# Two transformer layers with several attention branches, convolution and gated feed-forward

A Trainium2 kernel in Tile, and a series of changes to it. Each change is traced through the code, then its result is given.

`build` runs twice: a recording pass collects the order of the weight units, and the real pass streams them by that order. SP loads each unit into a `raw` tile (some into slots of tag `g`), ACT and DVE split it into a high and a low part in `whi`/`wlo` tiles (or in slots of tag `g`), and the PE multiplies the parts into eight PSUM banks of tag `ps`. For hidden units 5 to 20 of each layer `seven` replaces eight block products by seven, using block sums that Pool prepares in DRAM tiles `sums` with accumulating DMAs. `boundary` closes each half of a layer: it runs and normalises the output projection, adds the residual and, where a `head` follows, normalises and transposes for it. Dependences between tiles and the release of slots order the engines, and `manual_schedule` holds chosen engines to program order.

## The inputs

The reference program's inputs, by name, type and shape:

~~~text
x: float32 [1, 512, 1024]
norm_mix_pre: float32 [2, 1024]
norm_mix_post: float32 [2, 1024]
norm_ffn_pre: float32 [2, 1024]
norm_ffn_post: float32 [2, 1024]
w_in: float32 [2, 1024, 3608]
nsa_cmp_pos: float32 [2, 2, 32, 64]
nsa_cmp_w1: float32 [2, 2, 2048, 256]
nsa_cmp_w2: float32 [2, 2, 256, 64]
swa_sinks: float32 [2, 8]
conv_w: float32 [2, 31, 512]
conv_b: float32 [2, 512]
conv_ln_g: float32 [2, 512]
conv_ln_b: float32 [2, 512]
pool_w: float32 [2, 4, 128, 128]
pool_scale: float32 [2, 512]
w_branch: float32 [2, 4, 512, 1024]
w_gate: float32 [2, 1024, 4096]
w_o: float32 [2, 1024, 1024]
ffn_w_up: float32 [2, 1024, 5632]
ffn_conv_w: float32 [2, 3, 5632]
ffn_conv_b: float32 [2, 5632]
ffn_w_down: float32 [2, 2816, 1024]
~~~

## The kernel

This version passes the check below. Parts that the changes do not touch are left out, as marked.

~~~python
from collections import deque
from contextlib import ExitStack
import numpy as np
import concourse.bass as bass
import concourse.tile as tile
from concourse import mybir
F32 = mybir.dt.float32
F32R = mybir.dt.float32r
AF = mybir.ActivationFunctionType
ALU = mybir.AluOpType
AX = mybir.AxisListType
PSUM = bass.MemoryType.PSUM
DRAM = bass.MemoryType.DRAM
L = 2
D = 1024
S = 512
DFF = 2816
NP_ = DFF // 128
EPS = 1e-6
BIG = 1e30
C_GELU = 0.7978845608028654
O_AKV = 512
O_AG = 1280
O_DQ = 1304
O_DKV = 1816
O_B = 2072
O_C = 3096
WMAX = 1024
def place(k):
    if k[0] == "fs":
        return (16, 32, 32, 16)[k[2]]
    return 16 if k[0] in ("up", "pw", "wo", "dn") else 0
def unit_width(k):
    if k[0] == "fs":
        return (1024, 1024, 0, 0)[k[2]]
    return {"vt": 816, "w2": 640, "pw": 512, "up": 512}.get(k[0], 1024)
P_CW, P_CB, P_LG, P_LB, P_PS, P_FW, P_FB, P_POS, P_SK = 0, 124, 128, 132, 136, 140, 272, 316, 348
NPRM = 356
C_COS, C_SIN, C_CM, C_DM, C_CMP, C_RM, C_PT, C_BD, C_ID = 0, 512, 1024, 1536, 1792, 1920, 1924, 1988, 1992
NCST = 2120
NG = 60
NRAW = 5
NSPL = 4
MANUAL = {mybir.EngineType.SP, mybir.EngineType.Pool}
LT = 3
SCA = 2
SCD = 3
F_C = 2.5
F_T = 2.8
F_V = 1.6
Y_X = 2.0
Y_G = 6.0
Y_R = 3.0
Y_K = 6.0
T_R = 1.0
T_K = 3.0
T_A = 5.5
T_Q = 3.0
T_C = 5.0
W_LO = 0.22
SLACK = 0.9
SLACK0 = 0.6
SLACK2 = 1.5
MAXB = 1.5
SEVEN = set(range(5, NP_ - 1))
EVERY = 13.5
FROM = 80.0
H_2 = 1.0
H_T = 3.0
class Null:
    def __getattr__(self, n):
        return self
    def __call__(self, *a, **k):
        return self
    def __getitem__(self, i):
        return self
    def __enter__(self):
        return self
    def __exit__(self, *a):
        return False
def build(tc, x, wts, prm, gains, cst, out, order=None):
    nc = tc.nc
    recording = order is None
    order = [] if recording else order
    V, A, G, T, SP = nc.vector, nc.scalar, nc.gpsimd, nc.tensor, nc.sync
    with ExitStack() as ctx:
        pool = lambda name, bufs, **k: ctx.enter_context(tc.tile_pool(name=name, bufs=bufs, **k))
        pc = pool("cst", 1)
        pw = pool("w", 1)
        pm = pool("m", 1)
        pg = pool("g", 1)
        ps_ = pool("ps", 1, space=PSUM)
        pd = pool("dr", 1, space=DRAM)
        ctx.enter_context(tc.manual_schedule(engines=MANUAL))
        uid = [0]
        def nm(s):
            uid[0] += 1
            return f"{s}{uid[0]}"
        def slot(w=512, dt=F32, name="g"):
            return pg.tile([128, w], dt, tag="g", bufs=NG, name=nm(name))
        def small(w=8, name="sm"):
            return pg.tile([128, w], F32, tag="sm", bufs=32, name=nm(name))
        def bank(name="ps"):
            return ps_.tile([128, 512], F32, tag="ps", bufs=8, name=nm(name))
        def f(t):
            return t.bitcast(F32)
        def dram(src, offset, ap):
            return src if recording else bass.AP(tensor=src.tensor, offset=src.offset + offset, ap=ap)
        offs = []
        o = 0
        for _, k in order:
            offs.append(o)
            o += 128 * unit_width(k)
        pos = {"dma": 0, "spl": 0, "use": 0}
        raw, parts = {}, {}
        def w_early(i):
            if recording:
                return
            raw[i] = [slot(name="br") for _ in range(2)]
            for h in range(2):
                SP.dma_start(raw[i][h], dram(wts, offs[i] + h * 512, [[1024, 128], [1, 512]]))
        def w_dma():
            while pos["dma"] < len(order) and sum(not isinstance(r, list) for r in raw.values()) < NRAW:
                i = pos["dma"]
                w = unit_width(order[i][1])
                key = order[i][1]
                blk = lambda j, c: dram(wts, offs[j] + c, [[1024, 128], [1, 512]])
                if key[0] == "fs" and key[2]:
                    t = sums[order[i][0], key[1]]
                    if key[2] == 3:
                        raw[i] = [slot(name="rs")]
                        SP.dma_start(raw[i][0], t[:, 1536:2048])
                    else:
                        raw[i] = pw.tile([128, WMAX], F32, tag="raw", bufs=NRAW, name=nm("raw"))
                        if key[2] == 1:
                            SP.dma_start(raw[i], t[:, 0:1024])
                        else:
                            SP.dma_start(raw[i][:, 0:512], t[:, 1024:1536])
                            SP.dma_start(raw[i][:, 512:1024], blk(order.index((order[i][0], ("fs", key[1], 1))), 512))
                elif i not in raw and w:
                    raw[i] = pw.tile([128, WMAX], F32, tag="raw", bufs=NRAW, name=nm("raw"))
                    SP.dma_start(raw[i][:, :w], dram(wts, offs[i], [[w, 128], [1, w]]))
                pos["dma"] += 1
        sums, presum = {}, deque()
        def sum_up(l):
            if recording:
                return
            steps = {}
            for i, (ll, key) in enumerate(order):
                if ll != l or key[0] != "fs" or key[2]:
                    continue
                n = len([k for k in sums if k[0] == l])
                t = sums[l, key[1]] = pd.tile([128, 2048], F32, name=nm("sum"))
                b = lambda j, c, w=512: dram(wts, offs[j] + c, [[1024, 128], [1, w]])
                s2, s1, s3, s4 = (t[:, c:c + 512] for c in (0, 512, 1024, 1536))
                def copies(i=i, t=t, b=b, s1=s1, s2=s2):
                    SP.dma_start(s1, b(i + 1, 0))
                    SP.dma_start(s2, b(i, 0))
                    SP.dma_start(t[:, 1024:2048], b(i, 0, 1024))
                def one(i=i, b=b, s1=s1, s3=s3):
                    G.dma_start(s1, b(i + 1, 512), accum_op=ALU.add)
                    G.dma_start(s3, b(i + 1, 0), accum_op=ALU.add)
                def two(s1=s1, s2=s2):
                    G.dma_start(s2, s1, accum_op=ALU.add)
                def three(s2=s2, s4=s4):
                    G.dma_start(s4, s2, accum_op=ALU.add)
                for k, fn in ((0, copies), (5, one), (7, two), (9, three)):
                    steps.setdefault(n + k, []).append(fn)
            presum.extend(steps[k] for k in sorted(steps))
            credit_p[0] = -FROM
        credit_p = [0.0]
        def presums(us):
            credit_p[0] += us
            while presum and credit_p[0] >= EVERY:
                credit_p[0] -= EVERY
                for fn in presum.popleft():
                    fn()
        def split_tiles(i):
            ts = [pw.tile([128, WMAX + 128], F32R, tag=t, bufs=NSPL, name=nm(t)) for t in ("whi", "wlo")]
            return [t[:, place(order[i][1]):] for t in ts]
        def halves(i, *srcs):
            hi, lo = split_tiles(i)
            c = 0
            for s, n in srcs:
                A.activation(hi[:, c:c + n], s, AF.Copy)
                V.tensor_tensor(lo[:, c:c + n], s, f(hi[:, c:c + n]), op=ALU.subtract)
                c += n
            parts[i] = (hi, lo)
        def w_seven(i):
            r = raw.pop(i)
            halves(i, (r[0], 512) if isinstance(r, list) else (r, 1024))
        def w_split(q, roomy=False):
            if recording:
                return
            while pos["spl"] <= min(q, len(order) - 1):
                i = pos["spl"]
                w_dma()
                w = unit_width(order[i][1])
                if order[i][1][0] == "fs":
                    w_seven(i)
                    pos["spl"] += 1
                    w_dma()
                    continue
                r = raw.pop(i)
                if roomy:
                    hs, ls = [], []
                    for c in range(0, w, 512):
                        n = min(512, w - c)
                        hi, lo = slot(dt=F32R, name="bh"), slot(dt=F32R, name="bl")
                        src = r[c // 512] if isinstance(r, list) else r[:, c:c + n]
                        A.activation(hi[:, :n], src, AF.Copy)
                        V.tensor_tensor(lo[:, :n], src, f(hi[:, :n]), op=ALU.subtract)
                        hs.append(hi)
                        ls.append(lo)
                    parts[i] = (hs, ls)
                else:
                    hi, lo = split_tiles(i)
                    for c, s in ((0, r[0]), (512, r[1])) if isinstance(r, list) else ((0, r[:, :w]),):
                        n = 512 if isinstance(r, list) else w
                        A.activation(hi[:, c:c + n], s, AF.Copy)
                        V.tensor_tensor(lo[:, c:c + n], s, f(hi[:, c:c + n]), op=ALU.subtract)
                    parts[i] = (hi, lo)
                pos["spl"] += 1
                w_dma()
        def w_ahead(n=NSPL - 1):
            w_split(pos["use"] - 1 + n)
        def w_get(l, key):
            if recording:
                order.append((l, key))
                return nc, nc
            assert order[pos["use"]] == (l, key), (order[pos["use"]], key)
            w_split(pos["use"])
            p = parts.pop(pos["use"])
            pos["use"] += 1
            return p
        def wc(w, c, n=128):
            if isinstance(w, list):
                return w[c // 512][:, c % 512:c % 512 + n]
            return w[:, c:c + n]
        bg = deque()
        clk = {"pe": 0.0, "dve": 0.0, "slack": SLACK}
        def pe(us):
            clk["pe"] += us
        def dve(us):
            clk["dve"] = max(clk["dve"], clk["pe"]) + us
        def behind():
            return clk["dve"] - clk["pe"]
        due = []
        def later(us, fn):
            due.append([us, fn])
            due.sort(key=lambda e: e[0])
        def flush():
            while due:
                due.pop(0)[1]()
        def pump(us):
            for e in due:
                e[0] -= us
            while due and due[0][0] <= 0.0:
                due.pop(0)[1]()
            pe(us)
            presums(us)
            dve(W_LO * us)
            while bg and behind() < clk["slack"]:
                bg.popleft()()
        MM = 0.2133
        def mm(o, lhsT, rhs, start, stop, **kw):
            T.matmul(o, lhsT=lhsT, rhs=rhs, start=start, stop=stop, **kw)
        def t_group(ps, l, key, hi, lo):
            w, wl = w_get(l, key)
            n = len(hi)
            for kt in range(n):
                c = kt * 128
# ... lines 273 to 275 left out
                if kt == n // 2:
                    w_ahead()
                if kt % 2 == 1:
                    pump(6 * MM)
                    yield 6 * MM
        def proj(ps, l, key):
            return t_group(ps, l, key, [hT_hi[:, k, :] for k in range(8)], [hT_lo[:, k, :] for k in range(8)])
        def run(g):
            for _ in g:
                pass
        def hilo(src, scale=1.0, name="hl"):
            dve(0.62)
            hi = slot(dt=F32R, name=name + "h")
            lo = slot(dt=F32R, name=name + "l")
            if scale == 1.0:
                A.activation(hi, src, AF.Copy)
                V.tensor_tensor(lo, src, f(hi), op=ALU.subtract)
            else:
                A.activation(hi, src, AF.Copy, scale=scale)
                V.scalar_tensor_tensor(lo, src, scale, f(hi), op0=ALU.mult, op1=ALU.subtract)
            return hi, lo
        def load_gain(l, j):
            r = []
            for h in range(2):
                g = slot(name="gain")
                SP.dma_start(g, dram(gains, (l * 4 + j) * D + h * 512, [[0, 128], [1, 512]]))
                r.append(g)
            return r
        def load_x(src, t):
            hs = []
            for h in range(2):
                s = slot(name="xr")
                SP.dma_start(s, src[t * 128:(t + 1) * 128, h * 512:(h + 1) * 512])
                hs.append(s)
            return hs
        def rstd(a0, a1):
            v = small()
            V.tensor_scalar(v[:, 0:1], a0, EPS, a1, op0=ALU.add, op1=ALU.add)
            G.tensor_tensor(v[:, 1:2], v[:, 0:1], mhalf[:, 0:1], op=ALU.pow)
            return v[:, 1:2]
        def sumsq(src):
            j = slot(name="junk")
            a = small()
            A.activation(j, src, AF.Square, scale=1.0 / 32.0, accum_out=a[:, 0:1])
            return a[:, 0:1]
        class PreNorm:
            def __init__(self, gain):
                self.gain, self.sq, self.r, self.y = gain, {}, {}, {}
            def square(self, t, xs):
                self.sq[t] = (xs, [sumsq(xs[h]) for h in range(2)])
            def root(self, t):
                self.r[t] = rstd(*self.sq[t][1])
            def scale(self, t):
                xs = self.sq.pop(t)[0]
                self.y[t] = []
                for h in range(2):
                    o = slot(name="yn")
                    V.scalar_tensor_tensor(o, xs[h], self.r[t], self.gain[h], op0=ALU.mult, op1=ALU.mult)
                    self.y[t].append(o)
            def turn(self, *ts):
                bs = {}
                for t in ts:
                    y = self.y.pop(t)
                    for h in range(2):
                        bs[t, h] = bank("tr")
                        for k in range(4):
                            T.transpose(bs[t, h][:, k * 128:k * 128 + 128], y[h][:, k * 128:k * 128 + 128], ident)
                        bv = bs[t, h].rearrange("p (k t) -> p k t", k=4)
                        A.activation(hT_hi[:, h * 4:h * 4 + 4, t * 128:t * 128 + 128], bv, AF.Copy)
                for h in range(2):
                    for t in ts:
                        r = slice(h * 4, h * 4 + 4), slice(t * 128, t * 128 + 128)
                        bv = bs[t, h].rearrange("p (k t) -> p k t", k=4)
                        V.tensor_tensor(hT_lo[:, r[0], r[1]], bv, f(hT_hi[:, r[0], r[1]]), op=ALU.subtract)
        region = ExitStack()
        ffn_order = ExitStack()
        def in_order(*engines):
            region.enter_context(tc.manual_schedule(engines=set(engines)))
        E_A, E_V, E_T = mybir.EngineType.Activation, mybir.EngineType.DVE, mybir.EngineType.PE
        def head(l, keys, hooks):
            ws = [w_get(l, k) for k in keys]
            banks = [bank("hd") for _ in keys]
            for p in range(2):
                q = slice(p * 256, p * 256 + 256)
                for m, (w, wl) in enumerate(ws):
                    for kt in range(8):
                        c = kt * 128
                        mm(banks[m][:, q], wc(w, c), hT_hi[:, kt, q], kt == 0, False)
                        mm(banks[m][:, q], wc(wl, c), hT_hi[:, kt, q], False, False)
                    for kt in range(8):
                        mm(banks[m][:, q], wc(w, kt * 128), hT_lo[:, kt, q], False, kt == 7)
                        if kt == 0:
                            hooks.get(p * len(keys) + m + 0.5, lambda: None)()
                    hooks.get(p * len(keys) + m + 1.0, lambda: None)()
                    if p == 1 or m >= 2:
                        w_ahead()
            region.close()
            return banks
        def split_act(act, n):
            for kt in sorted(act)[:n]:
                if isinstance(act[kt][1], float):
                    act[kt] = hilo(act[kt][0], scale=act[kt][1], name="f")
        def boundary(l, name, act, nu, gp, gn, xsrc, store):
            last = gn is None
            TAIL = 4
            gpost = load_gain(l, gp)
            pre, yg, xn, r = {}, {}, {}, {}
            def one(hf, t, u, w, wl, k):
                kt = 2 * u + k
                hi, lo = act[kt]
                c = k * 512
                q = slice(t * 128, t * 128 + 128)
                mm(banks[t], hi[:, q], wc(w, c, 512), kt == 0, False)
                mm(banks[t], hi[:, q], wc(wl, c, 512), False, False)
                mm(banks[t], lo[:, q], wc(w, c, 512), False, kt == 2 * nu - 1)
            def w_tail():
                q = pos["use"] + TAIL - 1
                w_split(q - 1)
                w_split(q if last else q + 1, True)
            banks = [bank("tk") for _ in range(4)]
            for u in range(nu):
                split_act(act, 2 * u + 8)
                w, wl = w_get(l, (name, 0, u))
                if u < nu - 1:
                    for k in range(2):
                        for t in range(4):
                            one(0, t, u, w, wl, k)
                        if k == 0:
                            w_ahead()
                else:
                    for t in range(4):
                        for k in range(2):
                            one(0, t, u, w, wl, k)
                        if t == 1:
                            w_ahead()
                            if nu == TAIL:
                                w_tail()
# ... lines 413 to 416 left out
            xres = {t: load_x(xsrc, t) for t in range(2)}
            pn = None if last else PreNorm(load_gain(*gn))
            banks = [bank("tk") for _ in range(4)]
            for u in range(nu - TAIL):
                w, wl = w_get(l, (name, 1, u))
                for k in range(2):
                    for t in range(4):
                        one(1, t, u, w, wl, k)
                    if k == 0:
                        w_ahead()
                        if u == nu - TAIL - 1:
                            w_tail()
            tail = [(u, w_get(l, (name, 1, u))) for u in range(nu - TAIL, nu)]
            ffn_order.close()
            if not last:
                in_order(E_A, E_V, E_T)
                w_split(pos["use"] + 3, True)
            def a(t):
                s = sumsq(banks[t])
                o = slot(name="yg")
                V.tensor_tensor(o, banks[t], gpost[1], op=ALU.mult)
                yg[t] = (pre[t][0], o)
                r[t] = rstd(pre[t][1], s)
            def b(t):
                xn[t] = []
                for h in range(2):
                    o = slot(name="xn")
                    V.scalar_tensor_tensor(o, yg[t][h], r[t], xres[t][h], op0=ALU.mult, op1=ALU.add)
                    SP.dma_start(store[t * 128:(t + 1) * 128, h * 512:(h + 1) * 512], o)
                    xn[t].append(o)
                if t < 2:
                    xres[t + 2] = load_x(xsrc, t + 2)
                if not last:
                    pn.square(t, xn.pop(t))
            def some(t, units):
                for u, (w, wl) in units:
                    for k in range(2):
                        one(1, t, u, w, wl, k)
            for t in range(4):
                some(t, tail[:TAIL // 2])
                if not last:
                    if t >= 2:
                        pn.turn(t - 2)
# ... lines 460 to 462 left out
                a(t)
                if not last and t >= 1:
                    pn.scale(t - 1)
                b(t)
            if last:
                return None
            pn.root(3)
            pn.scale(3)
            return {H_2: lambda: pn.turn(2), H_T: lambda: pn.turn(3)}
        ident = pc.tile([128, 128], F32, name="ident")
        cs = pc.tile([128, NCST - 128], F32, name="cs")
        cos = cs[:, C_COS:C_COS + 512]
        sin = cs[:, C_SIN:C_SIN + 512]
        cm = cs[:, C_CM:C_CM + 512]
        dm = cs[:, C_DM:C_DM + 256]
        cmpm = cs[:, C_CMP:C_CMP + 128].rearrange("p (q n) -> p q n", q=4)
        rowm = cs[:, C_RM:C_RM + 4]
        ptab = cs[:, C_PT:C_PT + 64].rearrange("p (g n) -> p g n", g=4)
        bdm = cs[:, C_BD:C_BD + 4]
        mhalf = pm.tile([128, 16], F32, name="mhalf")
        G.memset(mhalf, -0.5)
        prm_tile = lambda: pc.tile([128, NPRM + 8], F32, tag="prm", bufs=1, name=nm("prm"))
        pr = prm_tile()
        hT_hi = pc.tile([128, 8, 512], F32R, name="hT_hi")
        hT_lo = pc.tile([128, 8, 512], F32R, name="hT_lo")
        scr = {}
        for l in range(L):
            scr[l, 0] = pd.tile([S, D], F32, name=f"scr{l}a")
            if l < L - 1:
                scr[l, 1] = pd.tile([S, D], F32, name=f"scr{l}b")
        def load_prm(l, t):
            SP.dma_start(t[:, :NPRM], prm[l])
            return t
        def rope(pa, pb, r, scale=1.0):
            a = slot(name="ra")
            b = slot(name="rb")
            A.activation(a, pa, AF.Copy, scale=scale)
            A.activation(b, pb, AF.Copy, scale=scale)
            r1, t1, r2, t2 = (slot(name="rt") for _ in range(4))
            dve(3.7)
# ... lines 503 to 505 left out
            V.tensor_tensor(t2, a, sin, op=ALU.mult)
            V.tensor_tensor(r1, r1, t1, op=ALU.subtract)
            V.tensor_tensor(r2, r2, t2, op=ALU.add)
            later(T_R, lambda: r.extend((hilo(r1), hilo(r2))))
            return a, b
        def stack(dst, row, src, srow):
            G.dma_start(f(dst[row:row + 32, :]), f(src[srow:srow + 32, :]))
        def stack_q(r1, r2, h):
            q = slot(dt=F32R, name="Q")
            for i, s in enumerate((r1[0], r2[0], r1[1], r2[1])):
                stack(q, 32 * i, s, 32 * h)
            return q
        def stack_k(r1, r2, p):
            ks = []
            for part in range(2):
                k = slot(dt=F32R, name="K")
                for i in range(2):
                    stack(k, 64 * i, r1[part], p)
                    stack(k, 64 * i + 32, r2[part], p)
                ks.append(k)
            return ks
        hooks = {}
        for l in range(L):
# ... lines 529 to 533 left out
            if l == 0:
                xs = [load_x(x, 0), load_x(x, 1)]
                gain = load_gain(0, 0)
                SP.dma_start(ident, cst[:, C_ID:])
                w_early(0)
                w_early(1)
                xs.append(load_x(x, 2))
                w_early(2)
                xs.append(load_x(x, 3))
                w_early(3)
                load_prm(0, pr)
                SP.dma_start(cs, cst[:, :C_ID])
                pn = PreNorm(gain)
                for t in range(2):
                    pn.square(t, xs[t])
                    pn.root(t)
                for t in range(2):
                    pn.scale(t)
                w_split(0, True)
                pn.turn(0, 1)
                w_split(1, True)
                pn.square(2, xs[2])
                pn.root(2)
                w_split(2, True)
                pn.scale(2)
                pn.square(3, xs[3])
                pn.root(3)
                w_split(3, True)
                pn.scale(3)
                hooks = {1.5: (lambda: pn.turn(2)), 2.5: (lambda: pn.turn(3))}
                xs = None
            nsink = small(name="nsink")
            V.tensor_scalar(nsink, pr[:, P_SK:P_SK + 8], -1.0, None, op0=ALU.mult)
            ka, kb, kcb, vcb = head(l, [("KA",), ("KB",), ("kc",), ("vc",)], hooks)
            hooks = {}
            sum_up(l)
            if not recording:
                for i, k in enumerate(order):
                    if k[0] == l and k[1][0] == "w1":
                        w_early(i)
            rk = []
            rope(ka, kb, rk)
            def stack_a(r, bi, g):
                K[bi, g] = stack_k(*r, (bi * 2 + g) * 32)
                done.add(("ka", bi, g))
            for j, (bi, g) in enumerate(((0, 0), (1, 0), (0, 1), (1, 1))):
                later(T_K + T_A * j, lambda r=rk, bi=bi, g=g: stack_a(r, bi, g))
            rk = None
            Fk = {}
            for kv, b in enumerate((kcb, vcb)):
                for g in range(2):
                    t = slot(name="F")
                    src = b[g * 64:g * 64 + 64, :]
                    A.activation(t[0:64, :], src, AF.Copy)
                    V.tensor_copy(t[64:128, 0:511], src[:, 1:512])
                    Fk[kv, g] = t
            def q_proj(name, g):
# ... lines 591 to 595 left out
                if name == "qa":
                    cmpq[g] = (hilo(a), hilo(b))
                    done.add(("cq", g))
                Q[name, g] = {}
                def put(h):
                    Q[name, g][h] = stack_q(*r, h)
                    done.add((name, g, h))
# ... lines 603 to 605 left out
            X = {(kv, jq): slot(dt=F32R, name="X") for kv in range(2) for jq in range(4)}
            def build_x(kv, g):
# ... lines 608 to 616 left out
                for jq in range(4):
                    d = X[kv, jq].rearrange("p (j c) -> p j c", c=128)
                    s = xv[:, jq * 4:jq * 4 + 4, :]
                    dh = d[:, :, g * 32:g * 32 + 32]
                    A.activation(dh, s, AF.Copy)
                    V.tensor_tensor(d[:, :, 64 + g * 32:96 + g * 32], s, f(dh), op=ALU.subtract)
            ga = slot(name="ga")
# ... lines 624 to 754 left out
                def parts_():
                    uC[i] = hilo(p)
                    done.add(("c", i))
                later(T_C, parts_)
            def c_mix():
# ... lines 760 to 771 left out
                yield 0.0
            def gates(n, first=False, last=False):
                oh = [O[n, k][0] for k in range(4)]
                ol = [O[n, k][1] for k in range(4)]
# ... lines 776 to 796 left out
                def first():
                    dve(0.35)
                    acc[i] = slot(name="acc")
                    V.tensor_scalar(acc[i], ct[i], w[:, 30:31], None, op0=ALU.mult)
                def tap(k):
                    dve(0.66)
                    V.scalar_tensor_tensor(acc[i][:, k:], ct[i][:, :512 - k], w[:, 30 - k:31 - k], acc[i][:, k:],
                                           op0=ALU.mult, op1=ALU.add)
                def fin():
                    dve(0.4)
                    del ct[i]
                    V.tensor_scalar(acc[i], acc[i], 0.5, pr[:, P_CB + i:P_CB + i + 1], op0=ALU.mult, op1=ALU.add)
                    done.add(("conv", i))
                bg.extend([first] + [lambda k=k: tap(k) for k in range(1, 31)] + [fin])
            def b_proj(i):
                pa = bank()
                yield from proj(pa, l, ("b", i))
                pg_ = bank()
                yield from proj(pg_, l, ("b", 4 + i))
                dve(0.66)
                th = slot(name="bth")
                A.activation(th, pg_, AF.Tanh, scale=0.5)
                ct[i] = slot(name="ct")
                V.scalar_tensor_tensor(ct[i], th, 1.0, pa, op0=ALU.add, op1=ALU.mult)
                conv_ops(i)
# ... lines 822 to 863 left out
                def parts_():
                    dve(1.24)
                    for r in (r1, r2):
                        hi, lo = slot(dt=F32R, name="kh"), slot(dt=F32R, name="kl")
                        A.activation(hi[0:64, :], r, AF.Copy)
                        V.tensor_tensor(lo[0:64, :], r, f(hi[0:64, :]), op=ALU.subtract)
                        hl.append((hi, lo))
                def put(g):
                    K[2, g] = stack_k(hl[0], hl[1], 32 * g)
                    done.add(("kd", g))
# ... lines 874 to 901 left out
            def cmp_norm(g):
                flush()
                dve(1.5)
                p, sm = pcT[g]
                p3 = p.rearrange("p (m n) -> p m n", n=32)
                V.tensor_reduce(sm, p3, AX.X, ALU.add)
                V.reciprocal(sm, sm)
                V.tensor_tensor(sm.rearrange("p (t h) -> p t h", t=4), sm.rearrange("p (t h) -> p t h", t=4),
                                gav[:, :, g * 4:g * 4 + 4], op=ALU.mult)
                V.tensor_tensor(p3, p3, sm[:, :, None].to_broadcast([128, 16, 32]), op=ALU.mult)
                pcT[g] = p
            def cmp_trans(g):
                pe(0.43)
                b = bank("cmpT")
                for t in range(4):
                    q = slice(t * 128, t * 128 + 128)
                    T.transpose(b[:, q], pcT[g][:, q], ident)
                pcT[g] = hilo(b, name="pcT")
            sm_state = {}
            def scale_p(p, r, on_act):
                if on_act:
                    A.activation(p, p, AF.Copy, scale=r)
                else:
                    V.tensor_scalar(p, p, r, None, op0=ALU.mult)
            def scores(u):
# ... lines 927 to 935 left out
                P = {3: p3, 2: p2[:, 0:384], 0: p2[:, 384:512], 1: p1[:, 0:256]}
                B = {3: b3, 2: b2[:, 0:384], 0: b2[:, 384:512], 1: b1[:, 0:256]}
                for i in (1, 2, 0, 3):
                    W = 128 * (i + 1)
# ... lines 940 to 947 left out
            def norm_p(u):
                dve(0.9)
                br, h = u
                P, sm = sm_state[u]
                V.reciprocal(sm[:, 0:4], sm[:, 0:4])
                V.tensor_tensor(sm[:, 0:4], sm[:, 0:4], gav[:, :, br * 8 + h], op=ALU.mult)
                for i in (3, 1, 2, 0):
                    scale_p(P[i], sm[:, i:i + 1], i >= SCA)
                sm_state[u] = P
            def trans(u):
                P = sm_state[u]
# ... lines 959 to 961 left out
                B = {0: ba, 1: bb[:, 0:384], 3: bb[:, 384:512], 2: bc[:, 0:256]}
# ... lines 963 to 974 left out
                def join():
                    dve(0.65)
                    tmp = slot(name="ot")
                    A.activation(tmp[0:64, :], b[64:128, :], AF.Copy)
                    k = n, h // 2
                    if h % 2 == 0:
                        ob[k] = slot(name="ob")
                    V.tensor_tensor(ob[k][(h % 2) * 64:(h % 2) * 64 + 64, :], b[0:64, :], tmp[0:64, :], op=ALU.add)
                def parts_():
                    O[n, h // 2] = hilo(ob.pop((n, h // 2)), name="oA")
                    if h == 7:
                        done.add(flag)
# ... lines 987 to 989 left out
            def vtile(br, g, j):
                return Vt[br][j // 2][:, j % 2, g, :]
            def pv(u):
                br, h = u
                g = h // 4
                PT = sm_state.pop(u)
# ... lines 996 to 1010 left out
            def d_scores(u):
# ... lines 1012 to 1020 left out
                P, B = {}, {}
# ... lines 1022 to 1037 left out
            def d_norm_p(u):
                dve(0.8)
                P, sm, es = sm_state[u]
                V.tensor_tensor(sm[:, 0:4], sm[:, 0:4], es[:, 0:4], op=ALU.add)
                V.reciprocal(sm[:, 0:4], sm[:, 0:4])
                for i in range(4):
                    scale_p(P[i], sm[:, i:i + 1], i >= SCD)
                sm_state[u] = P
            def d_trans(u):
                P = sm_state[u]
# ... lines 1048 to 1062 left out
            def d_pv(u):
                h = u[1]
                g = h // 4
                PT = sm_state.pop(u)
                b = bank("o")
                for j in range(4):
                    vs = vtile(2, g, j)
                    o = b[:, j * 128:min(512, j * 128 + 256)]
                    mm(o, vs, PT[j][0], j == 0, False, skip_group_check=True)
                    mm(o, vs, PT[j][1], False, j == 3, skip_group_check=True)
                pe(0.75)
                combine(3, h, b, "D")
            SC = {"cmp": lambda u: cmp_scores(u[1]), "d": d_scores}
            TR = {"cmp": lambda u: cmp_trans(u[1]), "d": d_trans}
            PV = {"cmp": lambda u: None, "d": d_pv}
            NP = {"cmp": lambda u: cmp_norm(u[1]), "d": d_norm_p}
# ... lines 1079 to 1159 left out
            for want in main_gen():
# ... lines 1161 to 1170 left out
                credit += want
                while (credit > 0 or behind() > MAXB) and state["alive"]:
                    r = step()
                    if r is None:
# ... lines 1175 to 1180 left out
            while presum:
                presums(EVERY)
            hooks = boundary(l, "wo", mhl, 4, 1, (l, 2), x if l == 0 else scr[l - 1, 1], scr[l, 0])
            mhl = None
            fa = {}
            nb = slot(name="nb")
            V.tensor_scalar(nb[:, 0:NP_], pr[:, P_FB + NP_:P_FB + 2 * NP_], -1.0, None, op0=ALU.mult)
            def ffn_pair(i, bs, sign=1.0):
                w = lambda k, s: pr[:, P_FW + k * 44 + s * NP_ + i:P_FW + k * 44 + s * NP_ + i + 1]
                us = [slot(name="fu") for _ in range(2)]
                for s in range(2):
                    j = P_FB + s * NP_ + i
# ... lines 1193 to 1200 left out
                fa[i] = us[1], sign
            hb = head(l, [("fu", 0), ("fu", NP_), ("fu", 1), ("fu", NP_ + 1)], hooks)
            ffn_pair(0, hb[0:2])
            ffn_pair(1, hb[2:4])
            ffn_order.enter_context(tc.manual_schedule(engines={E_T}))
            hb = None
            def v2(t):
                return t.rearrange("p (k t) -> p k t", k=2)
            form = {n: [] for n in ("d1", "d2", "d3", "d4")}
            def forms(h):
                def block(t, k, q):
                    return f(t[:, k * 4 + h * 2:k * 4 + h * 2 + 2, q * 256:q * 256 + 256])
                hi, lo = (lambda k, q: block(hT_hi, k, q)), (lambda k, q: block(hT_lo, k, q))
                sub, add = ALU.subtract, ALU.add
                a, b = slot(name="ta"), slot(name="tb")
                V.tensor_tensor(v2(a), hi(0, 0), hi(0, 1), op=sub)
                V.tensor_tensor(v2(b), lo(0, 0), lo(0, 1), op=sub)
                V.tensor_tensor(a, a, b, op=add)
                form["d1"].append(hilo(a, name="t1"))
                V.scalar_tensor_tensor(v2(b), v2(a), -1.0, hi(1, 1), op0=ALU.mult, op1=sub)
                V.tensor_tensor(v2(b), v2(b), lo(1, 1), op=sub)
                form["d2"].append(hilo(b, name="t2"))
                c = slot(name="tc")
                V.scalar_tensor_tensor(v2(c), v2(b), -1.0, hi(0, 0), op0=ALU.mult, op1=sub)
                V.tensor_tensor(v2(c), v2(c), lo(0, 0), op=sub)
                form["d3"].append(hilo(c, name="t3"))
                d = slot(name="td")
                V.scalar_tensor_tensor(v2(d), v2(b), -1.0, hi(1, 0), op0=ALU.mult, op1=sub)
                V.tensor_tensor(v2(d), v2(d), lo(1, 0), op=sub)
                form["d4"].append(hilo(d, name="t4"))
            def side(n, kt):
                if n in form:
                    return [t[:, (kt % 2) * 256:(kt % 2) * 256 + 256] for t in form[n][kt // 2]]
                k, q = n
                return [t[:, k * 4 + kt, q * 256:q * 256 + 256] for t in (hT_hi, hT_lo)]
            def product(b, w, c, n, first):
                o = b[:, 0:256]
                kw = {} if first else {"skip_group_check": True}
                for kt in range(4):
                    hi, lo = side(n, kt)
                    k = c + kt * 128
                    mm(o, wc(w[0], k), hi, first and kt == 0, False, **kw)
                    mm(o, wc(w[0], k), lo, False, False, **kw)
                    mm(o, wc(w[1], k), hi, False, kt == 3, **kw)
            rest = []
            def more():
                if rest:
                    rest.pop(0)()
            def seven(i):
                ba, bb, be = bank("sa"), bank("sb"), bank("se")
                sa, sb = slot(name="ca"), slot(name="cb")
                L_, R_ = slice(0, 256), slice(256, 512)
                w0 = w_get(l, ("fs", i, 0))
                w_ahead(1)
                product(ba, w0, 0, (0, 0), True)
                A.activation(sa[:, L_], ba[:, L_], AF.Copy)
                w_ahead(2)
                more()
                product(bb, w0, 512, (1, 0), True)
                V.tensor_tensor(bb[:, L_], bb[:, L_], sa[:, L_], op=ALU.add)
                w1 = w_get(l, ("fs", i, 1))
                w_ahead(2)
                product(ba, w1, 0, "d2", False)
                A.activation(sa[:, R_], ba[:, L_], AF.Copy)
                w_ahead()
                more()
                product(be, w1, 512, "d1", True)
                w2 = w_get(l, ("fs", i, 2))
                product(ba, w2, 0, "d3", False)
                A.activation(sb[:, L_], ba[:, L_], AF.Copy)
                w_ahead()
                def four():
                    product(ba, w2, 512, "d4", False)
                    V.tensor_tensor(ba[:, R_], be[:, L_], sb[:, L_], op=ALU.add)
                def three():
                    w3 = w_get(l, ("fs", i, 3))
                    product(be, w3, 0, (1, 1), False)
                    V.tensor_tensor(bb[:, R_], be[:, L_], sa[:, R_], op=ALU.add)
                    ffn_pair(i, [bb, ba], -1.0)
                rest.extend((four, three))
            forms(0)
            for i in range(2, NP_):
# ... lines 1283 to 1288 left out
                for s in range(2):
                    b = bank()
                    for k, _ in enumerate(proj(b, l, ("fu", s * NP_ + i))):
                        if k % 2 == 1 and s == 0:
                            more()
                    bs.append(b)
                    if s == 0 and i == NP_ - 1:
                        split_act(fa, 4)
                ffn_pair(i, bs)
            assert not rest
            form.clear()
            nb = None
            lastl = l == L - 1
            if not lastl:
                pr = load_prm(l + 1, prm_tile())
            hooks = boundary(l, "dn", fa, NP_ // 2, 3, None if lastl else (l + 1, 0), scr[l, 0],
                             out if lastl else scr[l, 1])
            fa = None
    return order
def _tables():
    c = np.zeros((128, NCST), np.float32)
# ... lines 1310 to 1314 left out
    c[:, C_COS:C_COS + 512] = np.tile(np.cos(ang).T, (4, 1))
    c[:, C_SIN:C_SIN + 512] = np.tile(np.sin(ang).T, (4, 1))
# ... lines 1317 to 1331 left out
def _pack(inp, order):
    r = np.arange
    w_in, w_gate, w_br = inp["w_in"], inp["w_gate"], inp["w_branch"]
    def kt(w):
        k, n = w.shape
        return w.reshape(k // 128, 128, n).transpose(1, 0, 2).reshape(128, -1)
    def akv(b, kv, g, lo, n):
        return O_AKV + ((b * 2 + kv) * 2 + g) * 64 + lo + r(n)
    cat = np.concatenate
    def unit(l, k):
        W = w_in[l]
# ... lines 1343 to 1404 left out
def kernel(**inputs):
# ... lines 1406 to 1414 left out
    args = {n: nc.dram_tensor(n, a.shape, F32, kind="ExternalInput").ap() for n, a in arrays.items()}
    o = nc.dram_tensor("out_0_dram", (S, D), F32, kind="ExternalOutput").ap()
# ... lines 1417 to 1421 left out
~~~

## The check

Each version is built for the chip and then run in the instruction-level simulator with its race detector on. The run must end, and the outputs must be finite and agree with the reference within bounds. A version can fail by a data race (a PSUM bank conflict among them), a semaphore race, a deadlock, NaN or inf, wrong values, a read of memory that it has not written, or a refusal by the build. The simulator fills memory that was never written with NaN and refuses most reads of bytes that still belong to an earlier tile. Tile gives a tile its slot at its first write; tiles of one tag take their slots in the order in which the code first writes them, while other ready work may be reordered; a deadlock over slots is found when the kernel is built.

## Change 1, to the kernel above

~~~diff
--- before.py
+++ after.py
@@ -26,10 +26,9 @@
 O_B = 2072
 O_C = 3096
 WMAX = 1024
+HEAD = {("KA",), ("KB",), ("kc",), ("vc",), ("fu", 0), ("fu", 1), ("fu", DFF // 128), ("fu", DFF // 128 + 1)}
 def place(k):
-    if k[0] == "fs":
-        return (16, 32, 32, 16)[k[2]]
-    return 16 if k[0] in ("up", "pw", "wo", "dn") else 0
+    return 16 if k[0] == "fs" or k in HEAD else 0
 def unit_width(k):
     if k[0] == "fs":
         return (1024, 1024, 0, 0)[k[2]]
@@ -87,7 +86,6 @@
         pool = lambda name, bufs, **k: ctx.enter_context(tc.tile_pool(name=name, bufs=bufs, **k))
         pc = pool("cst", 1)
         pw = pool("w", 1)
-        pm = pool("m", 1)
         pg = pool("g", 1)
         ps_ = pool("ps", 1, space=PSUM)
         pd = pool("dr", 1, space=DRAM)
@@ -367,8 +365,8 @@
                         if kt == 0:
                             hooks.get(p * len(keys) + m + 0.5, lambda: None)()
                     hooks.get(p * len(keys) + m + 1.0, lambda: None)()
-                    if p == 1 or m >= 2:
-                        w_ahead()
+                    if p == 1:
+                        w_ahead(m + 1)
             region.close()
             return banks
         def split_act(act, n):
@@ -430,7 +428,7 @@
             ffn_order.close()
             if not last:
                 in_order(E_A, E_V, E_T)
-                w_split(pos["use"] + 3, True)
+                w_split(pos["use"] + 3)
             def a(t):
                 s = sumsq(banks[t])
                 o = slot(name="yg")
@@ -479,7 +477,7 @@
         rowm = cs[:, C_RM:C_RM + 4]
         ptab = cs[:, C_PT:C_PT + 64].rearrange("p (g n) -> p g n", g=4)
         bdm = cs[:, C_BD:C_BD + 4]
-        mhalf = pm.tile([128, 16], F32, name="mhalf")
+        mhalf = pc.tile([128, 16], F32, name="mhalf")
         G.memset(mhalf, -0.5)
         prm_tile = lambda: pc.tile([128, NPRM + 8], F32, tag="prm", bufs=1, name=nm("prm"))
         pr = prm_tile()
@@ -549,16 +547,16 @@
                     pn.root(t)
                 for t in range(2):
                     pn.scale(t)
-                w_split(0, True)
+                w_split(0)
                 pn.turn(0, 1)
-                w_split(1, True)
+                w_split(1)
                 pn.square(2, xs[2])
                 pn.root(2)
-                w_split(2, True)
+                w_split(2)
                 pn.scale(2)
                 pn.square(3, xs[3])
                 pn.root(3)
-                w_split(3, True)
+                w_split(3)
                 pn.scale(3)
                 hooks = {1.5: (lambda: pn.turn(2)), 2.5: (lambda: pn.turn(3))}
                 xs = None
~~~

The change splits the head units into `whi`/`wlo` tiles instead of `g` slots, except those `w_tail` takes, places them by `HEAD`, delays `head`'s look-ahead and moves `mhalf` to `pc`. Two things are to be checked: whether `head`'s `w_ahead(m + 1)` reuses only tiles whose matmuls come earlier, and whether `w_split(pos["use"] + 3)` in `boundary` gets its slots without waiting on later tail matmuls.

Once `head` has taken its four units, `w_ahead(m + 1)` splits one further unit after each `m` of `p == 1`. With all four in `whi`, that split takes the tile of head unit `m`, whose last matmul, `kt == 7`, stands just above. This reuse points backwards and holds.

In layer 0's `boundary(l, "wo", ...)`, tail units 0 to 2 sit in `whi`, and `w_split(q if last else q + 1, True)` puts tail unit 3 and head unit 0 in `g`. `w_split(pos["use"] + 3)` then asks for three `whi` tiles. `NSPL` is 4: head unit 1 gets the slot of `("wo", 0, 3)`, and head unit 2 needs a tail unit's slot. `some(t, tail[:TAIL // 2])` reads units 0 and 1 until `t == 3`, and unit 2 enters `banks[3]` after them.

`in_order(E_A, E_V, E_T)` fixes program order. On the PE, `pn.turn(0)` at `t == 2` precedes those reads. It needs `pn.scale(0)` on DVE, which needs `sumsq(banks[0])` on ACT, which stands behind head unit 2's `A.activation`, which waits for the slot. The circle is closed.

Verdict: it deadlocks.

Result: the version deadlocked.

~~~text
DeadlockException: Deadlock detected!
Tile whi1259_5960 (needed by I-5962, InstActivation from kernel.py::218) is waiting for a slot of tag 'whi' of pool 'w' (bufs=4); all of that tag's slots are held by whi1215_5818, whi1218_5848, whi1224_5883, whi1256_5954.
Tile raw1261_5964 (needed by I-5965, InstDMACopy from kernel.py::140) is waiting for a slot of tag 'raw' of pool 'w' (bufs=5); all of that tag's slots are held by raw1220_5852, raw1226_5887, raw1231_5897, raw1236_5907, raw1258_5958.
If the tiles on a line above must be live at the same time, raise bufs= for their tag or give some of them another tag.
  line 1415, in kernel: with tile.TileContext(nc, schedule_with_timeline_sim=True) as tc:
~~~

## Change 2, to the kernel above

~~~diff
--- before.py
+++ after.py
@@ -26,10 +26,8 @@
 O_B = 2072
 O_C = 3096
 WMAX = 1024
-def place(k):
-    if k[0] == "fs":
-        return (16, 32, 32, 16)[k[2]]
-    return 16 if k[0] in ("up", "pw", "wo", "dn") else 0
+WOFF = 112
+PROBE = {(1, 6): 124, (1, 8): 120, (1, 10): 116, (1, 12): 108, (1, 14): 104, (1, 16): 96, (1, 18): 16}
 def unit_width(k):
     if k[0] == "fs":
         return (1024, 1024, 0, 0)[k[2]]
@@ -41,7 +39,7 @@
 NG = 60
 NRAW = 5
 NSPL = 4
-MANUAL = {mybir.EngineType.SP, mybir.EngineType.Pool}
+MANUAL = {mybir.EngineType.SP}
 LT = 3
 SCA = 2
 SCD = 3
@@ -63,8 +61,7 @@
 SLACK2 = 1.5
 MAXB = 1.5
 SEVEN = set(range(5, NP_ - 1))
-EVERY = 13.5
-FROM = 80.0
+EVERY = 22.0
 H_2 = 1.0
 H_T = 3.0
 class Null:
@@ -87,7 +84,6 @@
         pool = lambda name, bufs, **k: ctx.enter_context(tc.tile_pool(name=name, bufs=bufs, **k))
         pc = pool("cst", 1)
         pw = pool("w", 1)
-        pm = pool("m", 1)
         pg = pool("g", 1)
         ps_ = pool("ps", 1, space=PSUM)
         pd = pool("dr", 1, space=DRAM)
@@ -149,7 +145,7 @@
             for i, (ll, key) in enumerate(order):
                 if ll != l or key[0] != "fs" or key[2]:
                     continue
-                n = len([k for k in sums if k[0] == l])
+                n = len(sums)
                 t = sums[l, key[1]] = pd.tile([128, 2048], F32, name=nm("sum"))
                 b = lambda j, c, w=512: dram(wts, offs[j] + c, [[1024, 128], [1, w]])
                 s2, s1, s3, s4 = (t[:, c:c + 512] for c in (0, 512, 1024, 1536))
@@ -164,10 +160,9 @@
                     G.dma_start(s2, s1, accum_op=ALU.add)
                 def three(s2=s2, s4=s4):
                     G.dma_start(s4, s2, accum_op=ALU.add)
-                for k, fn in ((0, copies), (5, one), (7, two), (9, three)):
-                    steps.setdefault(n + k, []).append(fn)
+                for k, fn in enumerate((copies, one, two, three)):
+                    steps.setdefault(n + k, []).insert(0, fn)
             presum.extend(steps[k] for k in sorted(steps))
-            credit_p[0] = -FROM
         credit_p = [0.0]
         def presums(us):
             credit_p[0] += us
@@ -175,11 +170,11 @@
                 credit_p[0] -= EVERY
                 for fn in presum.popleft():
                     fn()
-        def split_tiles(i):
-            ts = [pw.tile([128, WMAX + 128], F32R, tag=t, bufs=NSPL, name=nm(t)) for t in ("whi", "wlo")]
-            return [t[:, place(order[i][1]):] for t in ts]
+        def split_tiles():
+            return [pw.tile([128, WMAX + 128], F32R, tag=t, bufs=NSPL, name=nm(t)) for t in ("whi", "wlo")]
         def halves(i, *srcs):
-            hi, lo = split_tiles(i)
+            o = PROBE.get((order[i][0], order[i][1][1]), WOFF)
+            hi, lo = (t[:, o:] for t in split_tiles())
             c = 0
             for s, n in srcs:
                 A.activation(hi[:, c:c + n], s, AF.Copy)
@@ -214,7 +209,7 @@
                         ls.append(lo)
                     parts[i] = (hs, ls)
                 else:
-                    hi, lo = split_tiles(i)
+                    hi, lo = split_tiles()
                     for c, s in ((0, r[0]), (512, r[1])) if isinstance(r, list) else ((0, r[:, :w]),):
                         n = 512 if isinstance(r, list) else w
                         A.activation(hi[:, c:c + n], s, AF.Copy)
@@ -479,7 +474,7 @@
         rowm = cs[:, C_RM:C_RM + 4]
         ptab = cs[:, C_PT:C_PT + 64].rearrange("p (g n) -> p g n", g=4)
         bdm = cs[:, C_BD:C_BD + 4]
-        mhalf = pm.tile([128, 16], F32, name="mhalf")
+        mhalf = pc.tile([128, 16], F32, name="mhalf")
         G.memset(mhalf, -0.5)
         prm_tile = lambda: pc.tile([128, NPRM + 8], F32, tag="prm", bufs=1, name=nm("prm"))
         pr = prm_tile()
@@ -1253,11 +1248,10 @@
                 w0 = w_get(l, ("fs", i, 0))
                 w_ahead(1)
                 product(ba, w0, 0, (0, 0), True)
-                A.activation(sa[:, L_], ba[:, L_], AF.Copy)
+                A.activation(bb[:, L_], ba[:, L_], AF.Copy)
                 w_ahead(2)
                 more()
-                product(bb, w0, 512, (1, 0), True)
-                V.tensor_tensor(bb[:, L_], bb[:, L_], sa[:, L_], op=ALU.add)
+                product(bb, w0, 512, (1, 0), False)
                 w1 = w_get(l, ("fs", i, 1))
                 w_ahead(2)
                 product(ba, w1, 0, "d2", False)
~~~

The change sets split offsets from `WOFF` and `PROBE`, takes Pool out of `MANUAL`, respaces the presum steps, and has `seven` copy `ba` into `bb` and accumulate a product there. Two things are to be checked: whether the written-bits of `bb[:, L_]` are set when `product(bb, w0, 512, (1, 0), False)` starts, and whether each `sums` tile is complete before `w_dma` loads it.

`A.activation(bb[:, L_], ba[:, L_], AF.Copy)` fills columns 0–255, and `product(bb, w0, 512, (1, 0), False)` passes start False to all twelve matmuls. The Trainium skill's page "PSUM — Partial Sum Buffer" states that ScalarE writes leave the written-bits alone and that a matmul without the start flag overwrites where a bit is clear. So the bank's former tile decides.

`head` starts again on columns 256–511 at `p` = 1. A start clears the whole bank's bits on the quadrants it writes, here all of them, so its banks leave with 0–255 clear. Its `banks[3]` is first written last, after both `turn` hooks. Six `proj` tiles (units 2 to 4) and `ba` follow. `bb` of unit 5 is the eighth tile, so when the eight banks are taken in turn it gets that same bank. There the first matmul overwrites the copy, and the `(0, 0)` product is lost.

The `sums` hold: a unit's steps keep their order on one `pd` tile, and `while presum:` issues them all before `boundary`, eighteen units ahead of `("fs", 5, 0)`. `ffn_pair` still receives a wrong `bb`.

Verdict: it gives wrong values.

Result: the version gave wrong values.

~~~text
output 0 (1, 512, 1024): relative error 8.061e-02 (under 2e-2 is asked for); farthest at (0, 218, 39): 2.7356350421905518 for 1.2479851245880127
~~~

## Change 3, to the kernel above

~~~diff
--- before.py
+++ after.py
@@ -26,10 +26,8 @@
 O_B = 2072
 O_C = 3096
 WMAX = 1024
-def place(k):
-    if k[0] == "fs":
-        return (16, 32, 32, 16)[k[2]]
-    return 16 if k[0] in ("up", "pw", "wo", "dn") else 0
+WOFF = 112
+PROBE = {(1, 6): 124, (1, 8): 120, (1, 10): 116, (1, 12): 108, (1, 14): 104, (1, 16): 96, (1, 18): 16}
 def unit_width(k):
     if k[0] == "fs":
         return (1024, 1024, 0, 0)[k[2]]
@@ -41,7 +39,7 @@
 NG = 60
 NRAW = 5
 NSPL = 4
-MANUAL = {mybir.EngineType.SP, mybir.EngineType.Pool}
+MANUAL = {mybir.EngineType.SP}
 LT = 3
 SCA = 2
 SCD = 3
@@ -63,8 +61,7 @@
 SLACK2 = 1.5
 MAXB = 1.5
 SEVEN = set(range(5, NP_ - 1))
-EVERY = 13.5
-FROM = 80.0
+EVERY = 22.0
 H_2 = 1.0
 H_T = 3.0
 class Null:
@@ -87,7 +84,6 @@
         pool = lambda name, bufs, **k: ctx.enter_context(tc.tile_pool(name=name, bufs=bufs, **k))
         pc = pool("cst", 1)
         pw = pool("w", 1)
-        pm = pool("m", 1)
         pg = pool("g", 1)
         ps_ = pool("ps", 1, space=PSUM)
         pd = pool("dr", 1, space=DRAM)
@@ -136,7 +132,7 @@
                             SP.dma_start(raw[i], t[:, 0:1024])
                         else:
                             SP.dma_start(raw[i][:, 0:512], t[:, 1024:1536])
-                            SP.dma_start(raw[i][:, 512:1024], blk(order.index((order[i][0], ("fs", key[1], 1))), 512))
+                            SP.dma_start(raw[i][:, 512:1024], blk(i - 1, 512))
                 elif i not in raw and w:
                     raw[i] = pw.tile([128, WMAX], F32, tag="raw", bufs=NRAW, name=nm("raw"))
                     SP.dma_start(raw[i][:, :w], dram(wts, offs[i], [[w, 128], [1, w]]))
@@ -149,7 +145,7 @@
             for i, (ll, key) in enumerate(order):
                 if ll != l or key[0] != "fs" or key[2]:
                     continue
-                n = len([k for k in sums if k[0] == l])
+                n = len(sums)
                 t = sums[l, key[1]] = pd.tile([128, 2048], F32, name=nm("sum"))
                 b = lambda j, c, w=512: dram(wts, offs[j] + c, [[1024, 128], [1, w]])
                 s2, s1, s3, s4 = (t[:, c:c + 512] for c in (0, 512, 1024, 1536))
@@ -164,10 +160,9 @@
                     G.dma_start(s2, s1, accum_op=ALU.add)
                 def three(s2=s2, s4=s4):
                     G.dma_start(s4, s2, accum_op=ALU.add)
-                for k, fn in ((0, copies), (5, one), (7, two), (9, three)):
-                    steps.setdefault(n + k, []).append(fn)
+                for k, fn in enumerate((copies, one, two, three)):
+                    steps.setdefault(n + k, []).insert(0, fn)
             presum.extend(steps[k] for k in sorted(steps))
-            credit_p[0] = -FROM
         credit_p = [0.0]
         def presums(us):
             credit_p[0] += us
@@ -175,11 +170,11 @@
                 credit_p[0] -= EVERY
                 for fn in presum.popleft():
                     fn()
-        def split_tiles(i):
-            ts = [pw.tile([128, WMAX + 128], F32R, tag=t, bufs=NSPL, name=nm(t)) for t in ("whi", "wlo")]
-            return [t[:, place(order[i][1]):] for t in ts]
+        def split_tiles():
+            return [pw.tile([128, WMAX + 128], F32R, tag=t, bufs=NSPL, name=nm(t)) for t in ("whi", "wlo")]
         def halves(i, *srcs):
-            hi, lo = split_tiles(i)
+            o = PROBE.get((order[i][0], order[i][1][1]), WOFF)
+            hi, lo = (t[:, o:] for t in split_tiles())
             c = 0
             for s, n in srcs:
                 A.activation(hi[:, c:c + n], s, AF.Copy)
@@ -214,7 +209,7 @@
                         ls.append(lo)
                     parts[i] = (hs, ls)
                 else:
-                    hi, lo = split_tiles(i)
+                    hi, lo = split_tiles()
                     for c, s in ((0, r[0]), (512, r[1])) if isinstance(r, list) else ((0, r[:, :w]),):
                         n = 512 if isinstance(r, list) else w
                         A.activation(hi[:, c:c + n], s, AF.Copy)
@@ -479,7 +474,7 @@
         rowm = cs[:, C_RM:C_RM + 4]
         ptab = cs[:, C_PT:C_PT + 64].rearrange("p (g n) -> p g n", g=4)
         bdm = cs[:, C_BD:C_BD + 4]
-        mhalf = pm.tile([128, 16], F32, name="mhalf")
+        mhalf = pc.tile([128, 16], F32, name="mhalf")
         G.memset(mhalf, -0.5)
         prm_tile = lambda: pc.tile([128, NPRM + 8], F32, tag="prm", bufs=1, name=nm("prm"))
         pr = prm_tile()
@@ -1253,11 +1248,10 @@
                 w0 = w_get(l, ("fs", i, 0))
                 w_ahead(1)
                 product(ba, w0, 0, (0, 0), True)
-                A.activation(sa[:, L_], ba[:, L_], AF.Copy)
+                A.activation(bb[:, L_], ba[:, L_], AF.Copy)
                 w_ahead(2)
                 more()
-                product(bb, w0, 512, (1, 0), True)
-                V.tensor_tensor(bb[:, L_], bb[:, L_], sa[:, L_], op=ALU.add)
+                product(bb, w0, 512, (1, 0), False)
                 w1 = w_get(l, ("fs", i, 1))
                 w_ahead(2)
                 product(ba, w1, 0, "d2", False)
~~~

The change sets offsets from `WOFF` and `PROBE`, unpins Pool, respaces the presums, loads a block from unit `i - 1`, and accumulates a product onto a copy in `bb`. Two things are to be checked: whether unit `i - 1` in `order` is `("fs", key[1], 1)` whenever `key[2]` is 2, and whether the written-bits of `bb[:, L_]` are set when the `(1, 0)` product starts.

`order` is the sequence of `w_get` calls. `seven(5)` ends with `rest.extend((four, three))`. In `seven(6)` the first `more()` runs `four`; the second runs `three`, which calls `w_get(l, ("fs", i, 3))` before the line for `w2`. The sequence is `("fs", 6, 0)`, `("fs", 6, 1)`, `("fs", 5, 3)`, `("fs", 6, 2)`, so unit `i - 1` is `("fs", 5, 3)`. Its width is 0, hence its offset is where `("fs", 7, 0)` begins. `blk(i - 1, 512)` fetches columns 512–1023 of that unit, and `four` multiplies `"d4"` by a foreign block. Unit 5, with `rest` empty, is spared; units 6 to 20 are not.

The bits are a second fault. The ACT copy into `bb` sets none, by the Trainium skill's page "PSUM — Partial Sum Buffer", and no start remains on `bb`. `head`'s second column half leaves banks with columns 0–255 clear, where the `(1, 0)` product overwrites the copy. The load needs no bank history: its block is wrong in `raw` before `four` runs, for fifteen of sixteen units, whatever the bank holds.

Verdict: it gives wrong values.

Result: the version gave wrong values.

~~~text
output 0 (1, 512, 1024): relative error 5.788e-01 (under 2e-2 is asked for); farthest at (0, 245, 317): -2.2243056297302246 for 6.571233749389648
~~~

## Change 4, to the kernel above

~~~diff
--- before.py
+++ after.py
@@ -26,10 +26,8 @@
 O_B = 2072
 O_C = 3096
 WMAX = 1024
-def place(k):
-    if k[0] == "fs":
-        return (16, 32, 32, 16)[k[2]]
-    return 16 if k[0] in ("up", "pw", "wo", "dn") else 0
+WOFF = 112
+PROBE = {(1, 6): 124, (1, 8): 120, (1, 10): 116, (1, 12): 108, (1, 14): 104, (1, 16): 96, (1, 18): 16}
 def unit_width(k):
     if k[0] == "fs":
         return (1024, 1024, 0, 0)[k[2]]
@@ -41,7 +39,7 @@
 NG = 60
 NRAW = 5
 NSPL = 4
-MANUAL = {mybir.EngineType.SP, mybir.EngineType.Pool}
+MANUAL = {mybir.EngineType.SP}
 LT = 3
 SCA = 2
 SCD = 3
@@ -87,7 +85,6 @@
         pool = lambda name, bufs, **k: ctx.enter_context(tc.tile_pool(name=name, bufs=bufs, **k))
         pc = pool("cst", 1)
         pw = pool("w", 1)
-        pm = pool("m", 1)
         pg = pool("g", 1)
         ps_ = pool("ps", 1, space=PSUM)
         pd = pool("dr", 1, space=DRAM)
@@ -175,11 +172,10 @@
                 credit_p[0] -= EVERY
                 for fn in presum.popleft():
                     fn()
-        def split_tiles(i):
-            ts = [pw.tile([128, WMAX + 128], F32R, tag=t, bufs=NSPL, name=nm(t)) for t in ("whi", "wlo")]
-            return [t[:, place(order[i][1]):] for t in ts]
+        def split_tiles():
+            return [pw.tile([128, WMAX + 128], F32R, tag=t, bufs=NSPL, name=nm(t)) for t in ("whi", "wlo")]
         def halves(i, *srcs):
-            hi, lo = split_tiles(i)
+            hi, lo = (t[:, WOFF:] for t in split_tiles())
             c = 0
             for s, n in srcs:
                 A.activation(hi[:, c:c + n], s, AF.Copy)
@@ -214,7 +210,7 @@
                         ls.append(lo)
                     parts[i] = (hs, ls)
                 else:
-                    hi, lo = split_tiles(i)
+                    hi, lo = split_tiles()
                     for c, s in ((0, r[0]), (512, r[1])) if isinstance(r, list) else ((0, r[:, :w]),):
                         n = 512 if isinstance(r, list) else w
                         A.activation(hi[:, c:c + n], s, AF.Copy)
@@ -479,7 +475,7 @@
         rowm = cs[:, C_RM:C_RM + 4]
         ptab = cs[:, C_PT:C_PT + 64].rearrange("p (g n) -> p g n", g=4)
         bdm = cs[:, C_BD:C_BD + 4]
-        mhalf = pm.tile([128, 16], F32, name="mhalf")
+        mhalf = pc.tile([128, 16], F32, name="mhalf")
         G.memset(mhalf, -0.5)
         prm_tile = lambda: pc.tile([128, NPRM + 8], F32, tag="prm", bufs=1, name=nm("prm"))
         pr = prm_tile()
~~~

The change places seven-product splits at `WOFF` and other splits at column 0, removes Pool from `MANUAL`, and allocates `mhalf` from `pc`. Two things are to be checked: whether the views `halves` stores in `parts` stay inside the `whi`/`wlo` tiles and match what `product` reads, and whether Pool's accumulating DMAs into `sums` keep their needed order without a manual schedule.

`split_tiles` makes tiles of `WMAX + 128` = 1152 columns, and `halves` writes at most 1024 from column 112, ending at 1136. `parts` stores the shifted views, so `product` counts from the same origin: `c` is 0 or 512, `kt` reaches 3, and the last column read is 1023. A `key[2] == 3` unit has 512 columns, and `three` reads only `c` = 0. Other units are written and read from column 0, at most 1024 wide. All reads lie inside what was written.

For one unit, `copies`, `one`, `two` and `three` touch a single `pd` tile. `one` accumulates into `s1` and `s3`, which `copies` wrote; `two` reads `s1`; `three` reads `s2`. Each is a tracked dependence that waits for the earlier DMA's completion, which the Trainium skill's page "DMA: Bandwidth & Descriptors" requires of an accumulate. The loads of `t` depend on them likewise. Without the manual schedule only independent Pool work can move, and first writes of one tag keep code order. `mhalf` keeps one buffer, written once by `G.memset`.

Verdict: it passes the check.

Result: the version passed the check.
